# A change to a kernel

A Trainium2 kernel in raw Bass. Each change is traced through the code before it is run; then its result is given, and at the end why.

## The inputs

From the reference program:

~~~python
D_MODEL = 1024
BATCH = 1
SEQ = 512
DEPTH = 2
GRID_W = 64
CTX_LEN = 256
EPS = 1e-6
F_GROUPS = 4
F_GROUP_DIM = D_MODEL // 16
F_WIDTH = F_GROUPS * F_GROUP_DIM
M_HEADS = 4
M_HEAD_DIM = 3 * D_MODEL // 32
M_WIDTH = M_HEADS * M_HEAD_DIM
M_CHUNK = 64
K_CONV = 5
A_HEADS = 4
A_NOPE = 64
A_ROPE = 32
A_V = 3 * D_MODEL // 32
A_WIDTH = A_HEADS * A_V
Q_LORA = D_MODEL // 4
KV_LORA = D_MODEL // 8
Q_BLOCK = 128
ROPE_THETA = 10000.0
MLP_HIDDEN = 4 * D_MODEL
IN_WIDTHS = (F_WIDTH, M_WIDTH, M_WIDTH, M_WIDTH, M_WIDTH, 4 * M_HEADS, Q_LORA, KV_LORA, A_ROPE)
IN_WIDTH = F_WIDTH + 4 * M_WIDTH + 4 * M_HEADS + Q_LORA + KV_LORA + A_ROPE
MIX_WIDTH = F_WIDTH + M_WIDTH + A_WIDTH
HEAD_DIM = 64
A_Q_HEADS = 8
A_KV_HEADS = 2
B_GROUPS = ((128, 1), (512, 4), (2048, 16))
B_HEADS = 4
N_B = len(B_GROUPS)
D_FF = 4 * D_MODEL
A_Q_W = A_Q_HEADS * HEAD_DIM
A_KV_W = A_KV_HEADS * HEAD_DIM
B_W = B_HEADS * HEAD_DIM
IN_W = sum(IN_SIZES)
_drawn_inputs = setup_inputs
def setup_inputs(seed=0):
    out = dict(first_inputs(seed))
    for name, value in second_inputs(seed + 1).items():
        if name != "x":
            out[name + "_2"] = value
    return out
def setup_inputs(seed=0):
    import zlib
    import numpy as np
    out = dict(_drawn_inputs(seed))
    spreads = {}
    factors = {'g_norm1': 8.0,
     'g_norm2': 4.667,
     'g_mlstm': 8.0,
     'g_q_norm': 8.0,
     'g_kv_norm': 8.0,
     'g_final': 3.007,
     'g_mix_2': 4.308,
     'q_norm_a_2': 8.0,
     'k_norm_a_2': 8.0,
     'q_norm_b_2': 8.0,
     'k_norm_b_2': 8.0}
    for name, (base, spread) in spreads.items():
        noise = np.random.default_rng([zlib.crc32(name.encode()), seed]).standard_normal(out[name].shape)
        drawn = base * np.exp(spread * noise) if base else spread * noise
        out[name] = __import__('jax').numpy.asarray(drawn.astype(out[name].dtype))
    for name, factor in factors.items():
        out[name] = (out[name] * factor).astype(out[name].dtype)
    return out
~~~

## The kernel

This version passes the check below. Parts that the changes do not touch are left out, as marked.

~~~python
from contextlib import ExitStack, contextmanager
import concourse.bass as bass
from concourse import mybir
P = 128
D = 1024
KC = D // P
S = 512
C = 256
T_ALL = S + C
NT = S // P
NTC = T_ALL // P
EPS = 1e-6
# ... lines 13 to 35 left out
class Tally:
# ... lines 37 to 45 left out
    def next(self, key, k=1):
        self.count[key] = self.count.get(key, 0) + k
        return self._value(key)
    def now(self, key, more=0):
        return self._value(key) + more
# ... lines 51 to 68 left out
def segments(n):
    return [(0, S)] if n == S else [(0, S), (S, n)]
def program(nc, io, per_pass):
    with ExitStack() as ctx:
        def sb(name, shape, dt=F32):
            return ctx.enter_context(nc.sbuf_tensor(name, shape, dt))
        def sem(name):
            return ctx.enter_context(nc.semaphore(name))
        x = sb("x", [P, KC, T_ALL])
        h_hi = sb("h_hi", [P, KC, T_ALL], F32R)
        h_lo = sb("h_lo", [P, KC, T_ALL], F32R)
# ... lines 80 to 86 left out
        ones = sb("ones", [P, P])
        prm = sb("prm", [P, PCOLS])
        cact = sb("cact", [P, 4, KC, 2])
        mod = sb("mod", [P, 48, 2])
        gain = sb("gain", [P, 2, KC, 2])
# ... lines 92 to 95 left out
        pp = [ctx.enter_context(nc.psum_tensor(f"pair{i}", [P, PAIR_COLS], F32)) for i in range(4)]
        H32, U32 = h_hi[:].bitcast(F32), u_hi[:].bitcast(F32)
# ... lines 98 to 100 left out
        def area(off, *shape, parts=P):
            n = 1
            for s in shape:
                n *= s
            assert off + n <= ARENA, (off, shape)
            v = arena[0:parts, off:off + n]
            if len(shape) == 2:
                v = v.rearrange("p (a b) -> p a b", b=shape[1])
            if len(shape) == 3:
                v = v.rearrange("p (a b c) -> p a b c", b=shape[1], c=shape[2])
            return v
# ... lines 112 to 114 left out
        tile_used = sem("tile_used")
        job_act = sem("job_for_act")
# ... lines 117 to 123 left out
        const_in = {n: sem(f"const_in_{n}") for n in ("start", "fourier", "mla", "gqa", "dilated", "prm")}
        mod_in = [sem(f"mod_in{i}") for i in range(MOD_FIRST)]
        mod_used = sem("mod_used")
        act_dve = sem("act_dve")
        act_pool = sem("act_pool")
        act_pe = sem("act_pe")
        dve_act = sem("dve_act")
        dve_pe = sem("dve_pe")
# ... lines 132 to 139 left out
        sq_free = sem("square_free")
        rope_done = sem("rope_done")
# ... lines 142 to 149 left out
        head_w = sem("head_weights_in")
        out_done = sem("out_done")
# ... lines 152 to 158 stand in the diff
        maxt = sem("max_transposed")
        maxt_sb = sem("max_rows_in_sbuf")
        st_ready = sem("scores_t_ready")
        st_probs = sem("probs_t_in_sbuf")
# ... lines 163 to 176 left out
        fold_first = [area(MOD_FIRST * KC * 256 + 8 * KC * 2 + i * S, 2, 256) for i in range(MOD_FIRST // 2)]
        fold_ring = [area(4 * T_ALL + i * S, 2, 256) for i in range(MOD_RING)]
# ... lines 179 to 186 stand in the diff
        f_v = area(1536, NTC, 512)
        f_c = area(8 * T_ALL, 2, NT, S)
# ... lines 189 to 241 left out
        g_sq = [area(GR0 + i * S, S) for i in range(2)]
        g_qg = [area(GR0 + (2 + i) * S, S) for i in range(2)]
        g_r = [area(GR0 + (4 + i) * S, S) for i in range(2)]
# ... lines 245 to 271 left out
        def head_units(n_q, q, k, v, scale, dv, chunks_ctx, p, pt, y):
            out = []
            for i in range(n_q):
                ctx_q = i >= NT
                keys = [(S, T_ALL)] if ctx_q else [(0, S), (S, T_ALL)]
# ... lines 277 to 289 left out
        def bank(b):
            return pp[b // 2][:, (b % 2) * S:(b % 2 + 1) * S]
# ... lines 292 to 360 left out
            with t.loop(n_tiles // 2, "tiles") as i:
# ... lines 362 to 370 left out
        def _(pe):
            t = Tally(pe, "pe", per_pass)
            pe.sem_inc(tile_used, 2)
            pe.sem_inc(mod_used, MOD_FIRST)
            pe.sem_inc(pv_done, 2)
            pe.sem_inc(st_used, 3)
            pe.sem_inc(dl_used, 3)
            def barrier():
                pe.drain().then_inc(phase, 1)
                pe.wait_ge(phase, t.next(phase, 4))
                pe.sem_inc(phase_seen, 1)
            def take_pair(p):
                pe.wait_ge(pair_free[p], t.next(pair_free[p]))
            def pair_read(p):
                pe.wait_ge(pair_free[p], t.now(pair_free[p], 1))
            def tile():
                slot = t.tile % 2
                t.tile += 1
                pe.wait_ge(w_lo_done, t.next("w_pe") + 2)
                return w_hi[slot], w_lo[slot]
            def passes(w, r):
                return ((w[0], r[0]), (w[0], r[1]), (w[1], r[0]))
            def feature_job(w, kc, rows, c0, m, width, rhs, n, p, signal, k_wait=None):
                take_pair(p)
                for k in range(kc):
                    if k_wait:
                        k_wait(k)
                    for i, (a, b) in enumerate(passes(w, rhs)):
                        for lo, hi in segments(n):
                            mm = pe.matmul(pp[p][0:m, lo:hi], a[0:rows, k * width + c0:k * width + c0 + m],
# ... lines 401 to 411 stand in the diff
                for at, tok in toks:
                    for k in range(KC):
                        for i, (a, b) in enumerate(passes(H, w)):
                            mm = pe.matmul(pp[p][:, at:at + m], a[:, k, tok], b[:, k * width + c0:k * width + c0 + m],
                                           start=(k == 0 and i == 0), stop=(k == KC - 1 and i == 2))
                mm.then_inc(signal, 1)
            def mod_column(tiles, i, at):
                return pp[3][:, bass.ds(i * (4 * tiles) + (S + at), 2)]
            def folded_products(tiles, i, s, sums, vectors):
# ... lines 421 to 425 left out
            def first_mod():
                pe.wait_ge(dve_pe, t.next(dve_pe))
                pe.sem_inc(phase_seen, 1)
                with t.loop(MODT // MOD_FIRST, "mod") as i:
                    for s in range(MOD_FIRST):
                        if s % 2:
                            pe.wait_ge(dve_pe, t.next(dve_pe))
                            folded_products(MOD_FIRST, i, s, fold_first[s // 2], 2)
                            continue
# ... lines 435 to 438 left out
                                               cact[:, 0, k, :], start=(k == 0), stop=(k == KC - 1))
                        mm.then_inc(mod_used, 1)
# ... lines 441 to 447 stand in the diff
                j = 0
                for _ in range(tiles):
                    w = tile()
                    if j == 0:
                        pair_read(0)
                        pair_read(1)
                    for c in range(per_tile):
                        feature_job(w, kc, rows, c * P, P, c_wide, U, n, j % 2,
                                    tile_used if c == per_tile - 1 else job_dve)
                        j += 1
# ... lines 458 to 466 stand in the diff
                        first = (lambda k: pe.wait_ge(hid_lo, t.next(hid_lo) + 2)) if half == 0 and c == 0 else None
                        feature_job(w, 4, P, c * P, P, 512, U, n, c % 2, tile_used if c == 3 else job_dve, first)
# ... lines 469 to 472 left out
            def mlp(n, layer):
                mlp_group(n, layer, 0, True)
                with t.loop(HID // GRP - 2, f"mlp{layer}") as i:
                    mlp_group(n, layer, i + 1, False)
# ... lines 477 to 485 stand in the diff
                nt = n // P
                for i in range(nt):
                    tok = slice(i * P, (i + 1) * P)
                    plain_job(i % 2, [(pp[i % 2][:, c * 256:(c + 1) * 256], f_pf[:, c, tok], f_b, True, True)
                                      for c in range(2)], job_dve)
                pair_read(0)
                pair_read(1)
# ... lines 493 to 501 left out
            def mlstm(n):
# ... lines 503 to 512 left out
                pe.wait_ge(dve_pe, t.next(dve_pe))
                for p, src in ((0, gi), (1, ga)):
# ... lines 515 to 517 left out
                    mm.then_inc(job_dve if p == 0 else job_act, 1)
# ... lines 519 to 523 left out
                def turn_output():
                    pe.wait_ge(dve_pe, t.next(dve_pe))
# ... lines 526 to 530 left out
                for h in range(MH):
                    for d in range(2):
                        pe.wait_ge(dve_pe, t.next(dve_pe))
# ... lines 534 to 541 left out
                    pe.wait_ge(dve_pe, t.next(dve_pe, 2))
# ... lines 543 to 604 left out
            def mla(n):
# ... lines 606 to 620 left out
                for h in range(MH):
# ... lines 622 to 633 left out
                    mm.then_inc(job_act, 1)
                    pair_read(0)
                    pair_read(1)
                    pe.wait_ge(dve_pe, t.next(dve_pe))
                    attend(head_units(n // P, a_qt, a_kt, a_vh, 96 ** -0.5, AV, True, a_p, a_pt, a_y))
                pe.wait_ge(yt_free, t.now(yt_free, 1))
                out_proj(MH, 96, n, 2, 4, 512)
            def bank_product(w, c0, width, slot, signal, k_wait=None):
                take_pair(slot)
                for k in range(KC):
                    if k_wait:
                        k_wait(k)
                    for i, (a, b) in enumerate(passes(w, H)):
                        mm = pe.matmul(bank(slot), a[:, k * width + c0:k * width + c0 + P], b[:, k, 0:S],
                                       start=(k == 0 and i == 0), stop=(k == KC - 1 and i == 2))
                mm.then_inc(signal, 1)
            def bank_rope(slot, sq, qg):
                pair_read(slot)
                take_pair(2)
                pe.matmul(bank(2), b_blk, sq, start=True, stop=True).then_inc(job_act, 1)
                take_pair(3)
                pe.matmul(bank(3), b_perm, qg, start=True, stop=True).then_inc(job_dve, 1)
            def gqa():
                for p in range(4):
                    pair_read(p)
                def values(w, i, slot, signal):
                    take_pair(slot)
                    for a in range(2):
                        for k in range(KC):
                            for n, (x_, w_) in enumerate(passes(H, w)):
                                mm = pe.matmul(bank(slot)[:, a * P:(a + 1) * P], x_[:, k, (2 * i + a) * P:(2 * i + a + 1) * P],
                                               w_[:, k * 256 + P:(k + 1) * 256],
                                               start=(k == 0 and n == 0), stop=(k == KC - 1 and n == 2))
                    mm.then_inc(signal, 1)
                def maxima(j):
                    pe.wait_ge(rope_done, t.next(rope_done) + 2)
                    halves = gqa_halves(j)
                    for i in range(NT):
                        pe.wait_ge(max_done, t.next(max_done))
                        for n in range(len(halves[0][0])):
                            for kv in range(2):
                                q, k = halves[kv][0][n]
                                mm = pe.matmul(bank(4 + 2 * (i % 2) + kv), q[:, i * P:(i + 1) * P], k,
                                               start=(n == 0), stop=(n == len(halves[0][0]) - 1))
                        mm.then_inc(max_scores, 1)
                def scores(s):
# ... lines 680 to 688 left out
                    for kv in range(2):
                        nm, sel = halves[kv][1]
                        mm = pe.matmul(bank(2 * (s % 2) + kv), sel, nm, start=False, stop=True)
                    mm.then_inc(st_ready, 1)
                def outputs(s):
# ... lines 694 to 696 left out
                        pe.wait_ge(st_free, t.next(st_free))
                    for kv in range(2):
# ... lines 699 to 719 stand in the diff
                    mm = pe.transpose(bank(2)[0:8, i * P:(i + 1) * P], g_mx[:, i, :], ident[:])
                mm.then_inc(maxt, 1)
                for s in range(4 * NT + 1):
                    if s < 4 * NT:
# ... lines 724 to 726 left out
                pe.wait_ge(st_free, t.now(st_free, 2))
            def dilated():
                barrier()
                pe.wait_ge(const_in["dilated"], t.next("dilated", 32))
# ... lines 731 to 752 left out
                def maxima(n, b):
                    if n != 1:
                        pe.wait_ge(rope_done, t.next(rope_done, 2) + 2)
                    take_unit(b)
                    scores(n, b, False).then_inc(dl_scores, 1)
# ... lines 758 to 789 left out
                def values(w, g, i):
                    take_pair(i)
                    for a in range(2):
                        tok = slice((2 * i + a) * P, (2 * i + a + 1) * P) if g == 0 else slice(2 * i + a, S, NT)
                        for k in range(KC):
                            for n, (x_, w_) in enumerate(passes(H, w)):
                                mm = pe.matmul(bank(i)[:, a * 256:(a + 1) * 256], x_[:, k, tok],
                                               w_[:, k * 256:(k + 1) * 256],
                                               start=(k == 0 and n == 0), stop=(k == KC - 1 and n == 2))
                    mm.then_inc(tile_used if i else job_act, 1)
# ... lines 800 to 889 left out
        def _(act):
            t = Tally(act, "act", per_pass)
            for p in range(4):
                act.sem_inc(pair_free[p], 1)
            act.sem_inc(st_probs, 2)
            def barrier():
                act.drain().then_inc(phase, 1)
                act.wait_ge(phase, t.next(phase, 4))
                act.sem_inc(phase_seen, 1)
            def finish(ins, *signals):
                ins.then_inc(own_act, 1)
                act.wait_ge(own_act, t.next(own_act))
                for s in signals:
                    act.sem_inc(s, 1)
            def split():
                slot = t.tile % 2
                t.tile += 1
                act.wait_ge(raw_in[slot], t.next(raw_in[slot], 16))
                act.wait_ge(tile_used, t.next("split"))
                act.activation(w_hi[slot][:], raw[slot][:], ACT.Copy).then_inc(w_hi_done, 1)
            def job(last=False):
                if last:
                    act.wait_ge(tile_used, t.now("split", 1))
                else:
                    act.wait_ge(job_act, t.next(job_act))
            def rsqrt_mean(out, psum, width, p, to=act_dve):
                finish(act.activation(out, psum, ACT.Ln, bias=eps[0:out.shape[0], 0:1], scale=1.0 / width),
                       *([pair_free[p]] if p is not None else []))
                act.activation(out, out, ACT.Exp, scale=-0.5).then_inc(to, 1)
# ... lines 919 to 923 left out
            def first_mod():
                act.dma_start(prm[:], io["prm"][0]).then_inc(const_in["prm"], 16)
                act.wait_ge(const_in["start"], 48)
                act.activation(cexp, cvec, ACT.Exp, scale=-1.0).then_inc(act_dve, 1)
                with t.loop(MODT // MOD_FIRST, "mod") as i:
# ... lines 929 to 931 left out
                            act.wait_ge(mod_used, used)
                            load_mod(0, mod_first, i, s)
# ... lines 934 to 940 stand in the diff
                        square(j, n)
                barrier()
                if early:
                    early()
                job()
                if which is None:
# ... lines 947 to 961 stand in the diff
                    act.wait_ge(mod_folded, t.next(mod_folded))
                    load_mod(layer + 1, mod_ring, i, s)
                def group(i, last):
# ... lines 965 to 967 left out
                    for half in range(2):
                        split()
                        if half:
                            load(0)
                        for c in range(2):
# ... lines 973 to 975 left out
                            act.activation(u_hi[:, 2 * half + c, 0:n], m_r[c][:, 0:n], ACT.Square).then_inc(hid_hi, 1)
# ... lines 977 to 982 left out
                if layer < 3:
                    act.dma_start(prm[:], io["prm"][layer + 1]).then_inc(const_in["prm"], 16)
# ... lines 985 to 990 left out
            def fourier_constants():
                act.dma_start(arena[:, 8 * T_ALL:8 * T_ALL + F_CONST], io["fconst"]).then_inc(const_in["fourier"], 16)
            def fourier(n):
# ... lines 994 to 997 left out
                for c in range(2):
                    job()
                    act.activation(u_hi[:, c, 0:n], pp[c][:, 0:n], ACT.Copy).then_inc(act_dve, 1)
                split()
            def mlstm(n):
# ... lines 1003 to 1014 left out
                act.activation(ga, ga, ACT.Ln, bias=ones[0:36, 0:1]).then_inc(act_dve, 1)
# ... lines 1016 to 1024 left out
                act.activation(emc.rearrange("p a b -> p (a b)"), pp[1][:, 0:NTC * 36], ACT.Exp).then_inc(pair_free[1], 1)
# ... lines 1026 to 1041 left out
                for h in range(MH):
# ... lines 1043 to 1060 left out
                    for j in range(NTC):
# ... lines 1062 to 1066 left out
                        for d in range(2):
                            row = 32 * d + h
                            for src, lo, hi in decay_parts(j, d, ctx_q):
                                ins = act.activation(dec[d][j % 2][:, lo:hi], src[:, lo:hi], ACT.Exp,
                                                     bias=ac[:, j, row:row + 1])
# ... lines 1072 to 1076 left out
            def attend(units, dest):
                m = len(units)
                for k in steps(units):
                    if 0 <= k - 4 < m and units[k - 4]["end"]:
                        job()
                        psum, hi, _, _ = dest(k - 4)
                        act.activation(hi, psum, ACT.Copy).then_inc(act_dve, 1)
                    if k < m:
# ... lines 1085 to 1087 left out
                        act.activation(u["p"][:, u["lo"]:u["hi"]], src[:, u["lo"]:u["hi"]], ACT.Exp,
                                       bias=nbc[:, k % 8:k % 8 + 1], scale=u["scale"],
# ... lines 1090 to 1095 left out
            def mla(n, layer):
                barrier()
                act.dma_start(arena[0:96, 5376:6400], io["mrope"]).then_inc(const_in["mla"], 16)
                act.dma_start(a_hw, io["headw"][layer * MH]).then_inc(head_w, 16)
                split()
                for c in range(2):
                    job(last=c == 1)
                    finish(act.activation(a_cq[:, c, 0:n], pp[c][:, 0:n], ACT.Copy), pair_free[c])
                    act.activation(a_sq[:, c, 0:n], a_cq[:, c, 0:n], ACT.Square).then_inc(act_dve, 1)
# ... lines 1105 to 1109 left out
                act.activation(a_sq[:, 0, :], a_ckv, ACT.Square).then_inc(pair_free[1], 1)
# ... lines 1111 to 1127 left out
            def rope_scaled(slot, col, qg, sq):
                act.wait_ge(rope_done, t.next(rope_done))
                act.activation(qg, bank(slot), ACT.Copy, scale=prm[:, col:col + 1]).then_inc(act_pool, 1)
                act.activation(sq, bank(slot), ACT.Square).then_inc(pair_free[slot], 1)
            def rope_root(out):
                job()
                rsqrt_mean(out, bank(2), 64, 2)
            def gqa():
                act.dma_start(arena[:, 0:B0], io["brope"][0]).then_inc(const_in["gqa"], 16)
                act.activation(g_sel, ident[:], ACT.Copy)
                def scaled(i, slot, last):
                    job(last=last)
                    rope_scaled(slot, PKA if i == 0 else PQA, g_qg[i % 2], g_sq[i % 2])
                def values(i, slot, last):
                    job(last=last)
                    src = bank(slot)[:, 0:2 * P].rearrange("p (a b) -> p a b", b=P)
                    act.activation(g_va[0][:, 2 * i:2 * i + 2, 0:64], src[:, :, 0:64], ACT.Copy)
                    act.activation(g_va[1][:, 2 * i:2 * i + 2, 64:128], src[:, :, 64:128], ACT.Copy)\
# ... lines 1146 to 1163 stand in the diff
                def sums(j):
                    act.wait_ge(st_used, t.now("st_base") + 4 * (j + 1) + 3)
                    act.activation(g_sum[0:64, :], bank(4 + 2 * (j % 2))[64:128, :], ACT.Copy)
                    act.activation(g_sum[64:128, :], bank(5 + 2 * (j % 2))[0:64, :], ACT.Copy).then_inc(act_dve, 1)
                def high(j):
                    act.wait_ge(dve_act, t.next(dve_act))
                    act.activation(u6_hi[:, j, :], g_y[j % 2], ACT.Copy).then_inc(act_dve, 1)
# ... lines 1171 to 1182 left out
            def dilated():
                barrier()
                act.dma_start(arena[:, 0:B0], io["brope"][1]).then_inc(const_in["dilated"], 16)
                act.dma_start(d_mask, io["mask"]).then_inc(const_in["dilated"], 16)
# ... lines 1187 to 1191 left out
                def values(g, i):
                    job(last=i == 1)
                    for a in range(2):
                        src = bank(i)[:, a * 256:(a + 1) * 256].rearrange("p (r h d) -> p r h d", r=2, h=2)
                        ins = act.activation(d_v[:, 4 * g + 2 * i + a, :, :].rearrange("p r (h d) -> p r h d", h=3)[:, :, 0:3:2, :],
                                             src, ACT.Copy)
                    ins.then_inc(pair_free[i], 1)
                def shifts():
                    act.wait_ge(dve_act, t.next(dve_act))
                    act.activation(d_nat[64:66, :], d_nat[0:2, :], ACT.Copy)
                    act.activation(d_res[64:66], d_res[0:2], ACT.Copy).then_inc(dl_shift, 1)
                def probs(pr, n, b):
# ... lines 1204 to 1206 left out
                    finish(act.activation(d_p[(4 * pr + n) % 3][:, :, 0:k], dil_unit(b)[:, :, 0:k], ACT.Exp,
                                          scale=64 ** -0.5),
                           dl_probs, *((pair_free[2], pair_free[3]) if b else (dl_unit_free,)))
                def sums():
                    act.wait_ge(dl_used, t.next(dl_used, 4) + 3)
                    act.activation(d_sum[0:64], halves(bank(6)[64:128, :]), ACT.Copy)
                    act.activation(d_sum[64:128], halves(bank(7)[0:64, :]), ACT.Copy).then_inc(act_dve, 1)
                def high(pr):
                    act.activation(halves(u6_hi[:, 4 + pr, :]), d_y[pr], ACT.Copy).then_inc(act_dve, 1)
# ... lines 1216 to 1271 left out
            act.dma_start(cvec.rearrange("p a b c -> p (a b c)"), io["cv"]).then_inc(const_in["start"], 16)
# ... lines 1273 to 1294 left out
        def _(dve):
            t = Tally(dve, "dve", per_pass)
            dve.sem_inc(w_lo_done, 2)
            dve.sem_inc(sq_free, 2)
            dve.sem_inc(decay_free, 2)
            dve.sem_inc(num_free, 1)
            dve.sem_inc(yt_free, 1)
            dve.sem_inc(rope_done, 2)
            dve.sem_inc(max_done, 2)
            dve.sem_inc(st_free, 2)
            dve.sem_inc(dl_unit_free, 1)
            dve.sem_inc(dl_out_free, 1)
            dve.sem_inc(mod_folded, MOD_RING)
            def barrier():
                dve.drain().then_inc(phase, 1)
                dve.wait_ge(phase, t.next(phase, 4))
                dve.sem_inc(phase_seen, 1)
            def finish(ins, *signals):
                ins.then_inc(own_dve, 1)
                dve.wait_ge(own_dve, t.next(own_dve))
                for s in signals:
                    dve.sem_inc(s, 1)
            def split():
                slot = t.tile % 2
                t.tile += 1
                t.next("split")
                dve.wait_ge(w_hi_done, t.next(w_hi_done))
                dve.tensor_tensor(w_lo[slot][:], raw[slot][:], w_hi[slot][:].bitcast(F32), ALU.subtract)\
                   .then_inc(w_lo_done, 1)
            def job(last=False):
                if last:
                    dve.wait_ge(tile_used, t.now("split", 1))
                else:
                    dve.wait_ge(job_dve, t.next(job_dve))
            def heard(k=1):
                dve.wait_ge(act_dve, t.next(act_dve, k))
            def residual(j, n, p, which, squares=False):
                for s, (a, b) in enumerate(segments(n)):
                    ins = dve.scalar_tensor_tensor(x[:, j, a:b], pp[p][:, a:b], mod[:, 16 + 24 * which + j, s:s + 1],
                                                   x[:, j, a:b], ALU.mult, ALU.add)
# ... lines 1335 to 1338 left out
                if j:
                    add_square(j - 1, n)
# ... lines 1341 to 1352 stand in the diff
                    split()
                    for c in range(per_tile):
# ... lines 1355 to 1357 left out
            def fold(layer, s, w, sums, vectors, signal):
                dve.wait_ge(mod_in[s], t.next(mod_in[s], 16))
                dve.sem_inc(phase_seen, 1)
# ... lines 1361 to 1379 left out
            def set_mod(tiles):
                dve.wait_ge(const_in["prm"], t.next("prm", 16))
                dve.wait_ge(mod_used, t.next(mod_used, tiles) + MOD_FIRST)
# ... lines 1383 to 1387 left out
            def norm(n, which=None, fresh=False):
                if fresh:
                    for j in range(KC):
                        if which == 0 and t.count.get("first", 0) == 0:
                            dve.sem_inc(x_done, 1)
# ... lines 1393 to 1395 left out
                heard()
                if which is None:
                    for j in range(KC):
                        finish(dve.scalar_tensor_tensor(x[:, j, 0:n], x[:, j, 0:n], gfin[:, j:j + 1], n_r[:, 0:n],
# ... lines 1400 to 1419 stand in the diff
                        dve.wait_ge(mod_used, t.next(mod_used) + MOD_FIRST - MOD_RING)
                        fold(layer + 1, s, mod_ring[s], fold_ring[s], 2 if layer == 0 else 1, mod_folded)
                def group(last):
                    for half in range(2):
                        split()
                        for c in range(2):
                            if 2 * half + c < MOD_RING:
                                ring_fold(2 * half + c)
                            dve.wait_ge(hid_hi, t.next(hid_hi))
                            dve.wait_ge(hid_full, t.next(hid_full) + 2)
                            dve.tensor_tensor(u_lo[:, 2 * half + c, 0:n], m_f[c][:, 0:n], U32[:, 2 * half + c, 0:n],
                                              ALU.subtract).then_inc(hid_lo, 1)
# ... lines 1432 to 1452 left out
            def mlstm(n):
# ... lines 1454 to 1478 left out
                ins.then_inc(dve_pe, 1)
# ... lines 1480 to 1563 left out
            def attend(units, dest):
                m = len(units)
                for k in steps(units):
                    if 0 <= k - 4 < m and units[k - 4]["end"]:
                        heard()
                        psum, _, hi32, lo = dest(k - 4)
                        dve.tensor_tensor(lo, psum, hi32, ALU.subtract).then_inc(yt_free, 1)
# ... lines 1571 to 1580 left out
                        dve.tensor_scalar(nbc[:, c:c + 1], mxc[:, c:c + 1], -u["scale"], None, ALU.mult)\
                           .then_inc(bias_done, 1)
                    if 0 <= k - 2 < m:
# ... lines 1584 to 1587 left out
                        dve.tensor_scalar(u["y"][:, u["y_col"]:u["y_col"] + u["dv"]], pp[3][:, 0:u["dv"]],
                                          rrc[:, c:c + 1], None, ALU.mult).then_inc(y_done, 1)
            def mla(n):
# ... lines 1591 to 1593 left out
                dve.tensor_tensor(a_acc[:, 0:n], a_sq[:, 0, 0:n], a_sq[:, 1, 0:n], ALU.add).then_inc(dve_pe, 1)
# ... lines 1595 to 1604 left out
                dve.wait_ge(const_in["mla"], t.next("mla", 16))
                dve.tensor_copy(a_kt[R, S:T_ALL], pp[1][R, S:T_ALL])
                dve.tensor_tensor(a_t1[R, :], pp[1][R, 0:S], a_cos[R, :], ALU.mult).then_inc(pair_free[1], 1)
                job(last=True)
                finish(dve.tensor_tensor(a_t2[R, :], pp[0][R, 0:S], a_sin[R, :], ALU.mult), pair_free[0])
                dve.tensor_tensor(a_kt[R, 0:S], a_t1[R, :], a_t2[R, :], ALU.add).then_inc(dve_pe, 1)
                for h in range(MH):
# ... lines 1612 to 1614 left out
                    dve.tensor_tensor(a_t1, pp[0][0:96, 0:S], a_cos, ALU.mult).then_inc(pair_free[0], 1)
                    job()
                    finish(dve.tensor_tensor(a_t2, pp[1][0:96, 0:S], a_sin, ALU.mult), pair_free[1])
                    dve.tensor_tensor(a_qt[:, 0:S], a_t1, a_t2, ALU.add).then_inc(dve_pe, 1)
                    attend(head_units(n // P, a_qt, a_kt, a_vh, 96 ** -0.5, AV, True, a_p, a_pt, a_y), mla_dest(h, n))
                out_proj(n, 2, 4, squares=True)
            def bank_rope(tm, qc, root, hi, lo, source, back):
                job()
                finish(dve.tensor_tensor(tm, bank(3), b_sin, ALU.mult), pair_free[3])
                dve.wait_ge(pool_dve, t.next(pool_dve))
                finish(dve.tensor_tensor(tm, tm, qc, ALU.add))
                heard()
                finish(dve.tensor_tensor(tm, tm, root, ALU.mult))
                finish(dve.tensor_copy(hi, source))
                finish(dve.tensor_tensor(lo, source, back, ALU.subtract), rope_done)
            def gqa():
                def rope(i):
                    hi, lo = (g_kh, g_kl) if i == 0 else (g_qh[:, i - 1, :], g_ql[:, i - 1, :])
                    bank_rope(g_tm, g_qc[i % 2], g_r[i % 2], hi, lo, g_tm, hi.bitcast(F32))
                def maxima(j):
                    for i in range(NT):
                        dve.wait_ge(max_scores, t.next(max_scores))
                        src = pp[2 + i % 2][:].rearrange("p (a b) -> p a b", b=S)
                        dve.tensor_reduce(g_mx[:, i, 2 * j:2 * j + 2], src, AX.X, ALU.max).then_inc(max_done, 1)
# ... lines 1639 to 1651 stand in the diff
                    finish(dve.reciprocal(g_sum, g_sum))
                    y = g_y[j % 2]
                    dve.tensor_tensor(y[0:64, :], bank(4 + 2 * (j % 2))[0:64, :], g_sum[0:64, :], ALU.mult)
                    finish(dve.tensor_tensor(y[64:128, :], bank(5 + 2 * (j % 2))[64:128, :], g_sum[64:128, :], ALU.mult),
                           st_free, dve_act)
                    heard()
                    dve.tensor_tensor(u6_lo[:, j, :], y, U632[:, j, :], ALU.subtract)
            def dilated():
                barrier()
                def rope(i):
                    g, a = i // 2, i % 2
                    hi, back, lo = (dil_part(t6, th, g, a) for t6, th in ((u6_hi, h_hi), (U632, H32), (u6_lo, h_lo)))
                    source = r_tm
                    if g:
                        source = r_tm.rearrange("p (u a b) -> p a b u", a=2, b=2)
                        hi, back, lo = (v.rearrange("p a (b u) -> p a b u", b=2) for v in (hi, back, lo))
                    bank_rope(r_tm, r_qc[i % 2], r_r[i % 2], hi, lo, source, back)
# ... lines 1669 to 1673 left out
                def maxima(n, b):
                    finish(masked(n, b))
                    if n < 2:
                        for at, width, c, _ in dil_blocks(n):
                            ins = dve.tensor_reduce(d_mx[0][:, c, :], dil_unit(b)[:, :, at:at + width], AX.X, ALU.max)
                    else:
                        ins = dve.tensor_reduce(d_mx[n - 1].rearrange("p c h -> p h c"), dil_scores(b, n), AX.X, ALU.max)
                    finish(ins, *freed(b))
# ... lines 1682 to 1694 left out
                def scaled(pr):
                    heard()
                    finish(dve.reciprocal(d_sum, d_sum))
                    dve.tensor_tensor(d_y[pr][0:64], halves(bank(6)[0:64, :]), d_sum[0:64], ALU.mult)
                    finish(dve.tensor_tensor(d_y[pr][64:128], halves(bank(7)[64:128, :]), d_sum[64:128], ALU.mult),
                           dl_out_free, *([dve_act] if pr else []))
                def low(pr):
                    heard()
                    dve.tensor_tensor(halves(u6_lo[:, 4 + pr, :]), d_y[pr], halves(U632[:, 4 + pr, :]), ALU.subtract)
# ... lines 1704 to 1761 left out
            dve.wait_ge(const_in["start"], 48)
# ... lines 1763 to 1784 left out
        def _(pool):
            t = Tally(pool, "pool", per_pass)
            pool.sem_inc(hid_full, 2)
            pool.sem_inc(hid_lo, 2)
            def barrier():
                pool.drain().then_inc(phase, 1)
                pool.wait_ge(phase, t.next(phase, 4))
# ... lines 1792 to 1803 stand in the diff
                        pool.wait_ge(hid_hi, t.next(hid_hi))
                        pool.wait_ge(hid_lo, t.next(hid_lo))
                        pool.tensor_tensor(m_f[i % 2][:, 0:n], m_r[i % 2][:, 0:n], m_r[i % 2][:, 0:n], ALU.mult)\
# ... lines 1807 to 1811 left out
            def mlstm(n):
# ... lines 1813 to 1821 left out
                for h in range(MH):
                    pool.wait_ge(act_pool, t.next(act_pool))
# ... lines 1824 to 1835 left out
            def rope_cos(count, qg, qc):
                for i in range(count):
                    pool.wait_ge(act_pool, t.next(act_pool))
                    pool.wait_ge(rope_done, t.next(rope_done))
                    pool.tensor_tensor(qc[i % 2], qg[i % 2], b_cos, ALU.mult).then_inc(pool_dve, 1)
            pool.memset(ones[:], 1.0)
# ... lines 1842 to 1848 left out
                norm(n)
                mlp(n, layer)
# ... lines 1851 to 1859 stand in the diff
                pool.memset(d_v[:, :, :, 64:128], 1.0)
                rope_cos(12, r_qg, r_qc)
# ... lines 1862 to 1867 left out
def _w_tile(w, cols=None, rows=P):
    import numpy as np
    k = w.shape[0] // rows
    t = np.zeros((P, TILE), w.dtype)
    t[:rows, :k * w.shape[1]] = w.reshape(k, rows, -1).transpose(1, 0, 2).reshape(rows, -1)
    return t
# ... lines 1874 to 1881 left out
def _weights(a):
    import numpy as np
    tiles = []
    fw, mw = 256, MH * MD
    for l in range(2):
# ... lines 1887 to 1907 left out
        tiles.append(_w_tile(w[:, cq0:cq0 + 256]))
        tiles.append(_w_tile(w[:, ckv0:ckv0 + 128]))
# ... lines 1910 to 1912 left out
        tiles.append(_w_tile(kr))
        oa = o[fw + mw:]
        for c in range(2):
            tiles.append(_w_tile(oa[:, c * 512:(c + 1) * 512], rows=AV))
# ... lines 1917 to 1925 stand in the diff
                tiles.append(_w_tile(np.concatenate([w[:, b:b + 128], w[:, b + 256:b + 384]], 1)))
            for g in range(3 if pr == 0 else 0):
                b = 768 + 768 * g
                tiles.append(_w_tile(w[:, b + 512:b + 768]))
        for i in range(8):
            b = 768 * 4 + 256 * i
            tiles.append(_w_tile(w[:, b:b + 256]))
        ba = a["w_branch_a_2"][l].reshape(2, 4, 64, D).transpose(1, 0, 2, 3).reshape(512, D)
        br = np.concatenate([ba, a["w_branch_b_2"][l]], 0)
# ... lines 1935 to 1979 left out
        (np.concatenate([np.cos(v) for v in (a16[0], a16[0], a16[1], a16[1])]),
         np.concatenate([-np.sin(a16[0]), np.sin(a16[0]), -np.sin(a16[1]), np.sin(a16[1])]),
         np.arange(64).reshape(2, 2, 16)[:, ::-1].reshape(-1)),
# ... lines 1983 to 1987 left out
        for half in range(2):
# ... lines 1989 to 2044 left out
    out.update(prm=prm, cv=np.ascontiguousarray(cv.transpose(1, 0, 2, 3).reshape(P, -1)), modw=modw, headw=headw)
# ... lines 2046 to 2063 left out
~~~

## The check

Each version is built for the chip and then run in the instruction-level simulator with its race detector on. The run must end, and the outputs must be finite and agree with the reference within bounds. A version can fail by a data race, a semaphore race, a deadlock, NaN or inf, wrong values, a read of memory that it has not written, or a refusal by the build. The simulator fills memory that was never written with NaN and refuses most reads of bytes that still belong to an earlier tile.

## Change 1, to the kernel above

~~~diff
--- before.py
+++ after.py
@@ -152,7 +152,7 @@
         x_in = sem("x_in")
         x_done = sem("x_chunk_final")
         h_ready = sem("h_chunk_ready")
-        t_even = sem("x_scaled_even")
+        last_sq = sem("last_square")
         mod_folded = sem("mod_folded")
         max_scores = sem("max_scores_ready")
         max_done = sem("max_reduced")
@@ -179,8 +179,7 @@
         n_sq = [area(i * T_ALL, T_ALL) for i in range(2)]
         n_acc = area(2 * T_ALL, T_ALL)
         n_r = area(3 * T_ALL, T_ALL)
-        n_t = [area((4 + i) * T_ALL, T_ALL) for i in range(2)]
-        n_f = [area((6 + i) * T_ALL, T_ALL) for i in range(2)]
+        n_t = [area((4 + i) * T_ALL, T_ALL) for i in range(4)]
         m_r = [area((8 + i) * T_ALL, T_ALL) for i in range(2)]
         m_f = [area((10 + i) * T_ALL, T_ALL) for i in range(2)]
         f_pf = area(0, 2, T_ALL)
@@ -401,11 +400,22 @@
                                            b[0:rows, k, lo:hi], start=(k == 0 and i == 0),
                                            stop=(k == kc - 1 and i == 2))
                 mm.then_inc(signal, 1)
+            def first_jobs(w, outs, n, signals):
+                for k in range(KC):
+                    h_wait(k)
+                    for c, out in enumerate(outs):
+                        for i, (a, b) in enumerate(passes(w, H)):
+                            for lo, hi in segments(n):
+                                mm = pe.matmul(out[:, lo:hi], a[:, k * 256 + c * P:k * 256 + (c + 1) * P], b[:, k, lo:hi],
+                                               start=(k == 0 and i == 0), stop=(k == KC - 1 and i == 2))
+                        if k == KC - 1:
+                            mm.then_inc(signals[c], 1)
             def plain_job(p, parts, signal):
                 take_pair(p)
                 for out, a, b, first, last in parts:
                     mm = pe.matmul(out, a, b, start=first, stop=last)
-                mm.then_inc(signal, 1)
+                if signal is not None:
+                    mm.then_inc(signal, 1)
             U, H = (u_hi, u_lo), (h_hi, h_lo)
             def token_job(w, c0, m, width, toks, p, signal):
                 take_pair(p)
@@ -441,7 +451,11 @@
             def norm(n):
                 barrier()
                 pe.wait_ge(dve_pe, t.next(dve_pe))
-                plain_job(0, [(pp[0][:, a:b], ones[:], n_acc[:, a:b], True, True) for a, b in segments(n)], job_act)
+                plain_job(0, [(pp[0][:, a:b], ones[:], n_acc[:, a:b], True, False) for a, b in segments(n)], None)
+                pe.wait_ge(last_sq, t.next(last_sq))
+                for a, b in segments(n):
+                    mm = pe.matmul(pp[0][:, a:b], ones[:], n_sq[1][:, a:b], start=False, stop=True)
+                mm.then_inc(job_act, 1)
             def h_wait(k):
                 pe.wait_ge(h_ready, t.next(h_ready))
             def out_proj(kc, rows, n, tiles, per_tile, c_wide):
@@ -458,9 +472,13 @@
             def mlp_group(n, layer, i, first_group):
                 for half in range(2):
                     w = tile()
+                    if first_group and half == 0:
+                        take_pair(0)
+                        take_pair(1)
+                        first_jobs(w, (pp[0], pp[1]), n, (job_act, tile_used))
+                        continue
                     for c in range(2):
-                        feature_job(w, KC, P, c * P, P, 256, H, n, c, tile_used if c else job_act,
-                                    h_wait if first_group and half == c == 0 else None)
+                        feature_job(w, KC, P, c * P, P, 256, H, n, c, tile_used if c else job_act)
                 for half in range(2):
                     w = tile()
                     for c in range(4):
@@ -477,9 +495,9 @@
                 mlp_group(n, layer, HID // GRP - 1, False)
             def fourier(n):
                 w = tile()
-                for c in range(2):
-                    feature_job(w, KC, P, c * P, P, 256, H, n, c, tile_used if c else job_act,
-                                None if c else h_wait)
+                take_pair(0)
+                take_pair(1)
+                first_jobs(w, (pp[0], pp[1]), n, (job_act, tile_used))
                 pair_read(0)
                 pair_read(1)
                 pe.wait_ge(const_in["fourier"], t.next("fourier", 16))
@@ -699,21 +717,26 @@
                         mm = pe.matmul(bank(4 + 2 * (j % 2) + kv), g_va[kv][:, c, :], g_p[s % 3][:, kv, :],
                                        start=(c == 0), stop=(c == NT - 1))
                     mm.then_inc(st_used, 1)
-                w = tile()
-                bank_product(w, 0, 256, 0, job_act, h_wait)
-                values(w, 0, 1, job_act)
+                take_pair(0)
+                take_pair(1)
+                first_jobs(tile(), (bank(0), bank(1)), S, (job_act, tile_used))
                 pe.wait_ge(const_in["gqa"], t.next("gqa", 16))
                 bank_rope(0, g_sq[0], g_qg[0])
+                w = tile()
+                bank_product(w, 0, 256, 0, job_act)
+                bank_rope(1, g_sq[1], g_qg[1])
+                bank_product(w, P, 256, 1, tile_used)
+                bank_rope(0, g_sq[0], g_qg[0])
+                t.next(rope_done)
+                maxima(0)
+                w = tile()
+                bank_product(w, 0, 256, 0, job_act)
+                bank_rope(1, g_sq[1], g_qg[1])
+                maxima(1)
+                values(w, 0, 1, job_act)
+                bank_rope(0, g_sq[0], g_qg[0])
                 values(w, 1, 0, tile_used)
-                bank_product(tile(), 0, P, 1, tile_used)
-                bank_product(tile(), 0, P, 0, tile_used)
-                t.next(rope_done)
-                for j in range(4):
-                    bank_rope(1 - j % 2, g_sq[(j + 1) % 2], g_qg[(j + 1) % 2])
-                    if j + 2 < 4:
-                        bank_product(tile(), 0, P, 1 - j % 2, tile_used)
-                    if j:
-                        maxima(j - 1)
+                maxima(2)
                 maxima(3)
                 pe.wait_ge(max_done, t.now(max_done, 2))
                 for i in range(NT):
@@ -934,7 +957,7 @@
             def square(j, n):
                 act.wait_ge(x_done, t.next(x_done))
                 act.wait_ge(sq_free, t.next(sq_free))
-                act.activation(n_sq[j % 2][:, 0:n], x[:, j, 0:n], ACT.Square).then_inc(act_dve, 1)
+                act.activation(n_sq[j % 2][:, 0:n], x[:, j, 0:n], ACT.Square).then_inc(act_dve if j < KC - 1 else last_sq, 1)
             def norm(n, which=None, fresh=False, early=None):
                 if fresh:
                     for j in range(KC):
@@ -947,15 +970,12 @@
                     rsqrt_mean(n_r[:, 0:n], pp[0][:, 0:n], D, 0)
                     return
                 finish(act.activation(n_r[:, 0:n], pp[0][:, 0:n], ACT.Ln, bias=eps[:, 0:1], scale=1.0 / D), pair_free[0])
-                finish(act.activation(n_r[:, 0:n], n_r[:, 0:n], ACT.Exp, scale=-0.5), act_dve, act_pool)
+                act.activation(n_r[:, 0:n], n_r[:, 0:n], ACT.Exp, scale=-0.5).then_inc(act_dve, 1)
                 for j in range(KC):
-                    if j % 2:
-                        act.wait_ge(dve_act, t.next(dve_act))
-                    else:
-                        act.wait_ge(t_even, t.next(t_even))
+                    act.wait_ge(dve_act, t.next(dve_act))
                     for s, (a, b) in enumerate(segments(n)):
-                        ins = act.activation(h_hi[:, j, a:b], n_t[j % 2][:, a:b], ACT.Identity,
-                                             bias=mod[:, 24 * which + j, s:s + 1], scale=gain[:, which, j, s:s + 1])
+                        ins = act.activation(h_hi[:, j, a:b], n_t[j % 4][:, a:b], ACT.Identity,
+                                             bias=mod[:, 24 * which + j, s:s + 1])
                     ins.then_inc(act_dve, 1)
             def mlp(n, layer):
                 def load_ring(i, s):
@@ -1146,18 +1166,19 @@
                        .then_inc(pair_free[slot], 1)
                 split()
                 scaled(0, 0, False)
+                scaled(1, 1, True)
+                rope_root(g_r[0])
+                split()
+                scaled(2, 0, False)
+                rope_root(g_r[1])
+                scaled(3, 1, True)
+                rope_root(g_r[0])
+                split()
+                scaled(4, 0, False)
+                rope_root(g_r[1])
                 values(0, 1, False)
                 rope_root(g_r[0])
                 values(1, 0, True)
-                split()
-                scaled(1, 1, True)
-                split()
-                scaled(2, 0, True)
-                for j in range(4):
-                    rope_root(g_r[(j + 1) % 2])
-                    if j + 2 < 4:
-                        split()
-                        scaled(j + 3, 1 - j % 2, True)
                 act.wait_ge(maxt, t.next(maxt))
                 act.activation(g_nm[0:8, :], bank(2)[0:8, :], ACT.Copy, scale=-1.0)
                 act.activation(g_nm[64:72, :], bank(2)[0:8, :], ACT.Copy, scale=-1.0).then_inc(maxt_sb, 1)
@@ -1341,12 +1362,15 @@
                 if j == KC - 1:
                     add_square(j, n)
             def add_square(j, n):
+                if j == KC - 1:
+                    dve.sem_inc(sq_free, 1)
+                    return
                 heard()
                 if j == 0:
                     ins = dve.tensor_copy(n_acc[:, 0:n], n_sq[0][:, 0:n])
                 else:
                     ins = dve.tensor_tensor(n_acc[:, 0:n], n_acc[:, 0:n], n_sq[j % 2][:, 0:n], ALU.add)
-                finish(ins, sq_free, *([dve_pe] if j == KC - 1 else []))
+                finish(ins, sq_free, *([dve_pe] if j == KC - 2 else []))
             def out_proj(n, tiles, per_tile, squares=False):
                 j = 0
                 for _ in range(tiles):
@@ -1400,20 +1424,26 @@
                                                         ALU.mult, ALU.mult), x_done)
                     return
                 def scaled(j):
-                    finish(dve.tensor_tensor(n_t[j % 2][:, 0:n], x[:, j, 0:n], n_r[:, 0:n], ALU.mult), dve_act)
+                    if j >= 4:
+                        dve.wait_ge(h_ready, t.now(h_ready) - (KC - j + 3))
+                    for s, (a, b) in enumerate(segments(n)):
+                        ins = dve.scalar_tensor_tensor(n_t[j % 4][:, a:b], x[:, j, a:b], gain[:, which, j, s:s + 1],
+                                                       n_r[:, a:b], ALU.mult, ALU.mult)
+                    ins.then_inc(dve_act, 1)
+                def low(j):
+                    heard()
+                    for s, (a, b) in enumerate(segments(n)):
+                        ins = dve.scalar_tensor_tensor(h_lo[:, j, a:b], n_t[j % 4][:, a:b],
+                                                       mod[:, 24 * which + j, s:s + 1], H32[:, j, a:b],
+                                                       ALU.add, ALU.subtract)
+                    ins.then_inc(h_ready, 1)
+                t.next(h_ready, KC)
+                scaled(0)
                 scaled(1)
                 for j in range(KC):
-                    if j % 2 == 0:
-                        dve.wait_ge(t_even, t.next(t_even))
-                        if j:
-                            scaled(j + 1)
-                    for s, (a, b) in enumerate(segments(n)):
-                        ins = dve.tensor_scalar(n_f[j % 2][:, a:b], n_t[j % 2][:, a:b], gain[:, which, j, s:s + 1],
-                                                mod[:, 24 * which + j, s:s + 1], ALU.mult, ALU.add)
-                    finish(ins)
-                    heard()
-                    dve.tensor_tensor(h_lo[:, j, 0:n], n_f[j % 2][:, 0:n], H32[:, j, 0:n], ALU.subtract)\
-                       .then_inc(h_ready, 1)
+                    low(j)
+                    if j + 2 < KC:
+                        scaled(j + 2)
             def mlp(n, layer):
                 def ring_fold(s):
                     if layer < 3:
@@ -1639,13 +1669,14 @@
                 split()
                 rope(0)
                 split()
+                rope(1)
+                rope(2)
                 split()
-                for j in range(4):
-                    rope(j + 1)
-                    if j + 2 < 4:
-                        split()
-                    if j:
-                        maxima(j - 1)
+                maxima(0)
+                rope(3)
+                maxima(1)
+                rope(4)
+                maxima(2)
                 maxima(3)
                 for j in range(4):
                     heard()
@@ -1792,12 +1823,6 @@
                 pool.sem_inc(phase_seen, 1)
             def norm(n):
                 barrier()
-                pool.wait_ge(act_pool, t.next(act_pool))
-                for j in range(0, KC, 2):
-                    if j:
-                        pool.wait_ge(h_ready, t.next(h_ready, 2) - 1)
-                    pool.tensor_tensor(n_t[0][:, 0:n], x[:, j, 0:n], n_r[:, 0:n], ALU.mult).then_inc(t_even, 1)
-                t.next(h_ready, 2)
             def mlp(n, layer):
                 def group():
                     for i in range(4):
@@ -1851,9 +1876,9 @@
             barrier()
             for layer in range(2, 4):
                 norm(S)
+                pool.wait_ge(const_in["gqa"], t.next("gqa", 16))
                 pool.memset(g_va[0][:, :, 64:128], 1.0)
                 pool.memset(g_va[1][:, :, 0:64], 1.0)
-                pool.wait_ge(const_in["gqa"], t.next("gqa", 16))
                 rope_cos(5, g_qg, g_qc)
                 barrier()
                 pool.wait_ge(const_in["dilated"], t.next("dilated", 32))
@@ -1917,9 +1942,10 @@
         tiles += _mlp_tiles(a["w_up"][l], a["w_down"][l])
     for l in range(2):
         w = a["w_in_2"][l]
-        tiles.append(_w_tile(w[:, 512:768]))
-        for j in range(4):
-            tiles.append(_w_tile(np.concatenate([w[:, 64 * b:64 * b + 64] for b in (j, j + 4)], 1)))
+        heads = [np.concatenate([w[:, 64 * b:64 * b + 64] for b in (j, j + 4)], 1) for j in range(4)]
+        keys, values = w[:, 512:640], w[:, 640:768]
+        for pair in ((keys, heads[0]), (heads[1], heads[2]), (heads[3], values)):
+            tiles.append(_w_tile(np.concatenate(pair, 1)))
         for pr in range(2):
             for g in range(3):
                 b = 768 + 768 * g + 128 * pr
~~~

### Trace

1. The hunks, in order.
   - Semaphore `t_even` becomes `last_sq`.
   - `n_t` has four slots at 3072, 3840, 4608 and 5376, and `n_f` is gone.
   - PE gains `first_jobs`, and `plain_job` accepts no signal.
   - PE norm adds `n_sq[1]` as a second product in pp[0].
   - First-tile products in mlp, fourier and gqa interleave two outputs.
   - PE gqa is reordered over three weight tiles.
   - ACT `square(7)` signals `last_sq`, norm drops its scale and the `act_pool` increment, and gqa is reordered.
   - DVE changes `add_square`, norm and gqa.
   - Pool norm keeps only the barrier, and the `g_va` memsets follow the constants wait.
   - The host packs gqa weights as (keys,h0), (h1,h2), (h3,values).

2. Square ring: can `square(7)` overwrite a live slot? It waits for `sq_free` at 8. The initial count is 2, so six adds (0 to 5) are needed, and add 5 was the last reader of slot 1. `square(0)` of the next norm needs 9, which is add 6. `square(1)` needs 10, which is the bare `sem_inc`. PE may have been the reader of slot 1, but ACT passed `job()` in norm after PE's final matmul. Closed. The count of `act_dve` falls to seven on both sides, and `dve_pe` moves to j=6 and stays one per norm.

3. Norm sum: PE starts both segments with `n_acc` (columns 0:512 and 512:768, two banks), waits for `last_sq`, and adds `n_sq[1]` with start=False. The Trainium skill's PSUM page says the first matmul clears only its own 2 KiB bank's bits and a later one adds where they are set. Each bank therefore holds sums 0..6 plus square 7. One `job_act` follows, and one `take_pair(0)` meets one release. The result is the full sum.

4. DVE norm order is s0 s1 l0 s2 l1 s3 l2 s4 l3 s5 l4 s6 l5 s7 l6 l7. Is slot reuse safe? With base B, `t.now(h_ready)` is B+8.
   - For j=4 the wait is B+8-7=B+1, so l0 is complete.
   - For j=7 it is B+4, so l3 is complete.
   - ACT's read of the same slot precedes l(j-4) through `heard()`.

   Does l(j) see s(j)? `heard()` waits for ACT's h_hi(j), which waited for `dve_act` from s(j). That chain covers the same-engine read after write, which the skill's VectorE page says program order does not make safe. Counts: eight `dve_act` increments and eight waits; `act_dve` has one Exp and eight h_hi against nine `heard()`. Values: `x*gain*r + mod` for high and low, the same mathematics as before.

5. Does `fold_ring` at 3072 hit n_t[0] or n_t[1] while l4 or l5 still read? l7's `heard()` waits for ACT 7, which waited for s7's completion, and s7 follows l5 on the strict FIFO queue. `finish` after a pair of writes, as for `y[0:64]` and `y[64:128]`, uses the same ordering. Further ring slots come after `hid_hi`, whose producer followed PE's eight `h_ready` waits. MOD_RING is not printed; slots 0 to 2 end at 4608, and slot 3 would be folded after those waits. This holds.

6. Pool lost its waits in norm. Can the `g_va` memset run early? It now follows const_in["gqa"]. That DMA is issued by ACT after it passed the norm's `job()` and all `dve_act` waits, so PE's reads of `n_acc` and `n_sq`, and s7's read of `n_r`, are finished. The address of `g_va` is unprinted. The old memset was not ordered after the late reads of `n_f` at 4608..6144, so the printed lines show no overlap with the new late n_t reads there. Removed Pool waits and ACT `act_pool` increments match, one per norm.

7. `first_jobs`: k=0 waits for h chunk 0, then output 0 and output 1 receive three products per segment. k=7 signals job_act, then tile_used. Outputs are pp[0]/pp[1], or bank(0)/bank(1) in gqa, always different banks, so neither start clears the other's bits. Eight `h_ready` waits remain per norm. In mlp and fourier ACT or the last-job wait consumes the signals in the old order.

8. gqa `job_act` order on PE:
   - 1 keys, 2 root0, 3 h1, 4 root1, 5 root2, 6 h3, 7 root3, 8 values0, 9 root4.

   ACT takes scaled0, root0, scaled2, root1, root2, scaled4, root3, values0, root4, with scaled1, scaled3 and values1 on tile_used. The lists agree. ACT, DVE and PE each advance three tiles, and the split at the head prefetches the next tile, consistent with `job(last)` waiting for split+1. The count changes by two per layer, so slot parity is kept. The definition of `n_tiles` is left out.

9. gqa cycles? scaled3 waits for `rope_done` 4, so rope1 is done; rope1 needs root1, already issued. ACT then runs root2 and split. DVE does rope1, rope2, the third split, then maxima(0). PE's maxima(0) waits for 2+2=4. ACT's split precedes scaled4, so the DVE split is served and PE reaches h3. rope3 needs root3 (job 7), issued by PE before maxima(1). rope4 needs job 9, issued before PE's maxima(2), while DVE has finished maxima(1). No circular wait.

10. gqa reuse: scaled2 writes g_sq[0] and g_qg[0] after `rope_done` 3, so rope0 and through it PE and Pool have read them. root2 rewrites g_r[0] after rope1; root3 rewrites g_r[1] after scaled4's wait for rope2; root4 rewrites g_r[0] after rope2. bank_rope slots 0,1,0,1,0 match scaled(i), and `pair_read` guards them. maxima(j) waits for 4+j, which is rope j+1.

11. Weights: column 0 of tile 3 is h3, and `values` reads `k*256+P`, the value half. Late H reads are safe because the dilated part still reads H afterwards. Two 128-wide parts give 2048 columns, the same as the keys and values tile before.

12. No fault was found. The riskiest new access is DVE's rewrite of n_t[j%4], closed by the `h_ready` wait at B+j-3; next is the moved `g_va` memset, closed by const_in["gqa"] as far as printed. The forecast is a pass, with hidden addresses as the remaining doubt.

Verdict before the run: it passes the check (chance of passing: 85 in 100).

### Result

The version failed with a data race.

~~~text
PsumBankConflict: PSUM bank conflict (core 0): PE WRITE(pair0) and the earlier Activation READ(pair0) both use PSUM bank 0, partitions 0-31, and nothing orders them: the earlier instruction is Activation instruction #901 and engine PE is only synchronized with Activation instructions through #899.
Prior Instruction I-15697 : ACT Activation out=[dt.float32@arena_set+2112:[[15360, 128], [128, 2], [1, 64]]] in=[dt.float32@pair0_set+64:[[1024, 128], [128, 2], [1, 64]], 0, 1, 0] func=ActivationFunctionType.Copy  update:S[pair_free0]++1
Current Instruction I-7842 :  PE Matmult wait:S[probs_t_in_sbuf]>=1 out=[dt.float32@pair0_set:[[1024, 128], [1, 512]]] in=[dt.float32r@u_hi_set:[[3072, 64], [1, 512]], dt.float32r@u_hi_set+2048:[[3072, 64], [1, 128]]] start_tensor_calc=True stop_tensor_calc=False tile_size=(64, 128) tile_position=(0, 0) 
~~~

## Trying a fix

The message pairs PE's write of pair0, bank 0, from u_hi with Activation #901, a Copy from pair0+64 that increments pair_free0. The copy is the second one of `values(1, 0, True)`. Change 1 moved the value products to the end, so `values(w, 1, 0, tile_used)` is the last user of bank 0 before `scores(0)` writes `bank(0)`. No later `take_pair(0)` or `pair_read(0)` stands in the printed lines. PE's `maxima(3)` follows `rope_done` of `rope(4)`, which only covers ACT through root4's Exp, the instruction before both copies: #899. The `maxt_sb` wait likely comes after scores' first products. Bank 1's copy precedes root4 and is covered. The repair must make PE wait for slot 0's release. One `pair_read(0)` after `maxima(3)` supplies it without delaying the maxima.

~~~diff
--- before.py
+++ after.py
@@ -739,4 +739,5 @@
                 maxima(2)
                 maxima(3)
+                pair_read(0)
                 pe.wait_ge(max_done, t.now(max_done, 2))
                 for i in range(NT):
~~~

`pair_read(0)` waits for one release beyond the takes so far, which is exactly #901's increment, so the write of bank 0 follows both copies. It does not alter the tally. ACT reaches values1 from root4 and PE's already issued `tile_used`, before it waits for `maxt`, so no cycle arises. The remaining risk is a second fault, later in the attention or in the dilated part, that this stop hid. Chance of passing: 88 in 100.

The patched version passed the check.

The passing run confirms that the release wait on slot 0 removes the conflict; the patched version was not run on a chip. The patch cures the fault and keeps the new order. It gives up a possible overlap of the last copies with the transposes, which write only bank 2; the same wait before the score loop would also do. "No later `take_pair(0)`" holds only up to scores: `take_pair(i)` in dilated's `values` follows. The lines that place the `maxt_sb` wait are left out, but the message bears the placement out: ACT signals `maxt_sb` after both copies, so a PE that had passed that wait would be synchronized beyond #901.

## Why change 1 failed

A PE write and an ACT read of one bank and quadrant must be ordered, as the Trainium skill's PSUM page requires. Before the change, the last two `bank_rope` calls ran `pair_read` on slots 1 and 0 after each slot's last product.

On a chip an overlap would raise `PSUM_COLLISION` and can corrupt the read, and an early write could replace values not yet copied. How often the timing allows it is not run.

The trace in hindsight. Step 10 stopped short: "bank_rope slots 0,1,0,1,0 match scaled(i), and `pair_read` guards them." That is true, but it covers the rope readers only.

The removed loop closed the hand-over to scores in its trips j=2 and j=3. No step listed those two waits as removed. The patched version restores the one for slot 0; the release of slot 1 comes before root4 on ACT, and PE learns of root4 through `rope_done`.

Step 8 counted `job_act` correctly but had already placed `values1` on `tile_used`, outside the chain to root4; reading the ACT order there would have shown the copies after the root. Step 12 ranked the `n_t` and `g_va` accesses highest and never visited the hand-over from products to scores.

To carry over. When a reorder changes which job uses a PSUM bank last, find what orders that job's read before the next phase's write of the bank, be it a wait on the release or a chain through another engine. A wait reached through another engine covers only the reader's instructions issued before the signal in that chain.
